# Split the last batch's large A load in two, give the PE a third load wait per trip, and rebalance the last B products between VectorE and TensorE

A Trainium2 kernel in Tile, reviewed for correctness before it was run.

## The reference

~~~python
import numpy as np
def setup_inputs():
    B, N = 8, 2176
    return {
        "a": np.random.randn(B, N, N).astype(np.float32),
        "b": np.random.randn(B, N, N).astype(np.float32),
    }
def reference(a, b):
    prod = np.matmul(a, b)
    traces = np.diagonal(prod, axis1=1, axis2=2).sum(axis=-1)
    return traces.astype(np.float32)
import numpy as _np_drawn
_drawn = setup_inputs
def setup_inputs():
    _np_drawn.random.seed(228853995)
    return _drawn()
~~~

## The kernel before

This version passed the check below.

~~~python
from contextlib import ExitStack
import concourse.bass as bass
import concourse.tile as tile
from concourse import mybir
from concourse._compat import with_exitstack
class Counted:
    def __init__(self, nc, name):
        self.sem, self.count = nc.alloc_semaphore(name), 0
    def by(self, ins, n=1):
        ins.then_inc(self.sem, n)
        self.count += n
        return self.count
@with_exitstack
def tile_matmul_trace_kernel(
    ctx: ExitStack,
    tc: tile.TileContext,
    a: bass.AP,
    b: bass.AP,
    out: bass.AP,
):
    nc = tc.nc
    P = 128
    BATCH, N, N2 = a.shape
    assert N == N2 and N % P == 0
    NT = N // P
    SIX, FIVE = 6, 5
    TWICE = 2 * SIX
    assert TWICE + FIVE == NT
    LAST = BATCH - 1
    bf16 = mybir.dt.bfloat16
    f32 = mybir.dt.float32
    MUL, ADD = mybir.AluOpType.mult, mybir.AluOpType.add
    SLOTS = 3
    HALF = 8 * P
    const = ctx.enter_context(tc.tile_pool(name="const", bufs=1))
    big = ctx.enter_context(tc.tile_pool(name="big", bufs=1))
    psum = ctx.enter_context(tc.tile_pool(name="psum", bufs=1, space=bass.MemoryType.PSUM))
    at = big.tile([P, NT, N], bf16, tag="at")
    a_six = big.tile([P, TWICE, N], bf16, tag="a_six")
    b_six = big.tile([P, TWICE, N], bf16, tag="b_six")
    five = big.tile([P, FIVE, N], bf16, tag="five")
    identity32 = const.tile([P, P], f32, tag="identity32")
    identity16 = const.tile([P, P], bf16, tag="identity16")
    ones = const.tile([P, 1], f32, tag="ones")
    sums = const.tile([P, 2 * LAST], f32, tag="sums")
    late = const.tile([P, 8], f32, tag="late")
    diagonal = const.tile([P, P], bf16, tag="diagonal")
    result = const.tile([P, BATCH], f32, tag="result")
    slots = [psum.tile([P, 8, P], f32, tag=f"aT{k}", name=f"aT{k}") for k in range(SLOTS)]
    trace_ps = psum.tile([P, P], f32, tag="trace")
    total = psum.tile([1, 2 * LAST + 1], f32, tag="total")
    groups = [(0, SIX), (SIX * P, SIX), (TWICE * P, FIVE)]
    def tiles_of(rows, start, m):
        words = rows.bitcast(f32)
        dst = at[:, :, start:start + P * m].rearrange("q v (p r) -> q v p r", r=m)
        pairs, singles = [], []
        for first, bm in groups:
            v = first // P
            if bm % 2 == 0:
                for t in range(bm // 2):
                    pairs.append((v + 2 * t, first // 2 + t, bm // 2))
            else:
                singles += [(v + r, first + r, bm) for r in range(bm)]
        for v, c0, step in pairs:
            yield (
                [(f32, r, words[:, r, c0:c0 + step * (P - 1) + 1:step]) for r in range(m)],
                dst[:, v:v + 2, :, :],
                lambda ps: ps[:, 0:m, :].bitcast(bf16).rearrange("q r (p s) -> q s p r", s=2),
            )
        each = 16 // m
        for at0 in range(0, len(singles), each):
            some = singles[at0:at0 + each]
            yield (
                [
                    (bf16, n * m + r, rows[:, r, c0:c0 + step * (P - 1) + 1:step])
                    for n, (_, c0, step) in enumerate(some) for r in range(m)
                ],
                dst[:, some[0][0]:some[0][0] + len(some), :, :],
                lambda ps, k=len(some): ps.bitcast(bf16).rearrange("q a b -> q (a b)")[
                    :, 0:k * m * P
                ].rearrange("q (n r p) -> q n p r", r=m, p=P),
            )
    six_tiles = [
        t for g in range(2)
        for t in tiles_of(a_six[:, g * SIX:(g + 1) * SIX, :], g * SIX * P, SIX)
    ]
    five_tiles = list(tiles_of(five, TWICE * P, FIVE))
    tiles = five_tiles + six_tiles
    EACH, HEAD = len(tiles), len(five_tiles)
    on_vector = [n for n in range(EACH) if n % 4 == 3]
    on_scalar = [n for n in range(EACH) if n % 4 != 3]
    def flat(t):
        return t.rearrange("p r k -> p (r k)")
    def six(src):
        return src[0:TWICE * P, :].rearrange("(g p r) k -> p g (r k)", g=2, r=SIX)
    def rows_of(src, start, m, r0, r1):
        return src[start:start + P * m, :].rearrange("(p r) k -> p (r k)", r=m)[:, r0 * N:r1 * N]
    by_twos = "p (g r) k -> p g (r k)"
    def last_b(v):
        if v < TWICE:
            return b_six[:, v, :]
        return five[:, v - TWICE, :]
    class Piece:
        def __init__(self, v0, v1, lo=0, hi=N):
            self.v0, self.v1, self.lo, self.hi = v0, v1, lo, hi
            t, base = (b_six, 0) if v0 < TWICE else (five, TWICE)
            start, m = next((s, m) for s, m in groups if s <= v0 * P < s + m * P)
            r0, r1 = v0 - start // P, v1 - start // P
            assert r1 <= m and (v1 - v0 == 1 or (lo, hi) == (0, N))
            self.dst = flat(t[:, v0 - base:v1 - base, :])[:, lo:hi + (v1 - v0 - 1) * N]
            src = b[LAST, start:start + P * m, :].rearrange("(p r) k -> p (r k)", r=m)
            self.src = src[:, r0 * N + lo:(r1 - 1) * N + hi]
    pieces = [
        Piece(TWICE, NT), Piece(0, 6), Piece(6, 8), Piece(8, 9), Piece(9, 10), Piece(10, 11),
        Piece(11, 12, 6 * P, N), Piece(11, 12, 2 * P, 6 * P), Piece(11, 12, 0, 2 * P),
    ]
    shares = [
        (0, N, 0), (0, N, 0), (0, 0, 7), (0, 0, 6), (0, 0, 6), (HALF, N, 2),
        (6 * P, 11 * P, 0), (0, 0, 0), (0, 0, 0),
    ]
    with tc.tile_critical(no_gpsimd_drain=True):
        def counted(name):
            return Counted(nc, name)
        first_row, unread = counted("first_row"), nc.alloc_semaphore("unread")
        d_a6, d_a5, d_b6, d_b5 = (counted(f"load_{x}") for x in ("a6", "a5", "b6", "b5"))
        d_late = [counted(f"late{n}") for n in range(len(pieces))]
        zeros, ready, cast = counted("zeros"), counted("ready"), counted("cast")
        moved, made = nc.alloc_semaphore("moved"), nc.alloc_semaphore("made")
        free = [nc.alloc_semaphore(f"free{k}") for k in range(SLOTS)]
        scalar_done, vector_done = counted("scalar_done"), counted("vector_done")
        product, early, added = counted("product"), counted("early"), counted("added")
        parts, summed, resulted = counted("parts"), counted("summed"), counted("resulted")
        stored, issued = counted("stored"), counted("issued")
        sp = nc.sync
        words = flat(b_six[:, 0:2, :].bitcast(f32))
        first_row.by(sp.dma_start(out=words, in_=rows_of(a[0], TWICE * P, FIVE, 0, 1)), 16)
        for n in range(BATCH):
            if n == 0:
                sp.wait_ge(cast.sem, 2)
            for load in (d_a5, d_a6):
                sp.wait_ge(load.sem, 16 * (n + 1))
                sp.sem_inc(moved)
        gp = nc.gpsimd
        def fetch(count, dst, src):
            count.by(gp.dma_start(out=dst, in_=src), 16)
        for n in range(BATCH):
            if n == 0:
                fetch(d_a5, flat(five[:, 1:, :]), rows_of(a[0], TWICE * P, FIVE, 1, FIVE))
                fetch(d_a6, a_six.rearrange(by_twos, g=2), six(a[0]))
                gp.wait_ge(zeros.sem, 2)
                for t in (identity32, identity16):
                    ready.by(gp.affine_select(
                        out=t, in_=t, compare_op=mybir.AluOpType.not_equal, fill=1.0, base=0,
                        pattern=[[-1, P]], channel_multiplier=1,
                    ))
            else:
                gp.wait_ge(product.sem, 2 * n - 1)
                fetch(d_a5, flat(five), rows_of(a[n], TWICE * P, FIVE, 0, FIVE))
                gp.wait_ge(made, EACH * n)
                fetch(d_a6, a_six.rearrange(by_twos, g=2), six(a[n]))
            gp.wait_ge(made, EACH * n + HEAD)
            if n < LAST:
                fetch(d_b5, flat(five), rows_of(b[n], TWICE * P, FIVE, 0, FIVE))
                if n == 0:
                    gp.wait_ge(cast.sem, 2)
                else:
                    gp.wait_ge(product.sem, 2 * n)
                fetch(d_b6, b_six.rearrange(by_twos, g=2), six(b[n]))
                continue
            for k, piece in enumerate(pieces):
                if k == 1:
                    gp.wait_ge(product.sem, 2 * n)
                fetch(d_late[k], piece.dst, piece.src)
        for _ in range(20):
            gp.sem_inc(unread)
        gp.drain()
        pe = nc.tensor
        pe.wait_ge(ready.sem, 3)
        for k in range(SLOTS):
            pe.sem_inc(free[k])
        with pe.Fori(0, BATCH):
            for n, (moves, _, _) in enumerate(tiles):
                if n in (0, HEAD):
                    pe.wait_ge(moved, 1).then_inc(moved, -1)
                ps = slots[n % SLOTS]
                pe.wait_ge(free[n % SLOTS], 1).then_inc(free[n % SLOTS], -1)
                for dtype, place, src in moves:
                    if dtype == f32:
                        last = pe.transpose(ps[:, place, :], src, identity32)
                    else:
                        ps16 = ps.bitcast(bf16).rearrange("q a b -> q (a b)")
                        last = pe.transpose(ps16[:, place * P:(place + 1) * P], src, identity16)
                last.then_inc(made, 1)
        pe.wait_ge(product.sem, 2 * LAST)
        early.by(pe.matmul(total[:, 0:2 * LAST], ones, sums, start=True, stop=True))
        pe.wait_ge(scalar_done.sem, BATCH)
        pe.wait_ge(vector_done.sem, BATCH)
        work = []
        for k, (piece, (lo, hi, more)) in enumerate(zip(pieces, shares)):
            mine = []
            for v in range(piece.v0, piece.v1):
                row = last_b(v)
                for c in range(piece.lo, piece.hi, P):
                    if not lo <= c < hi:
                        mine.append((k, at[:, v, c:c + P], row[:, c:c + P]))
            work += mine
            if more:
                x = at[:, piece.v1 - 1, :]
                work += [(k, x[:, 0:P], x[:, 0:4 * P])] * more
        waited, real = -1, [w for w in work if w[2].shape[-1] == P]
        for w in work:
            k, x, y = w
            if k != waited:
                pe.wait_ge(d_late[k].sem, 16)
                waited = k
            if y.shape[-1] == P:
                ins = pe.matmul(trace_ps, x, y, start=w is real[0], stop=w is real[-1])
            else:
                pe.matmul(slots[0][:, 0:4, :], x, y, start=True, stop=True)
        added.by(ins)
        middle = N // 2
        act = nc.scalar
        act.wait_ge(first_row.sem, 16)
        cast.by(act.copy(out=five[:, 0, :middle], in_=words[:, :middle]))
        for n in range(BATCH):
            for t in on_scalar:
                _, dst, view = tiles[t]
                if t == on_scalar[0] and n:
                    act.wait_ge(product.sem, 2 * n)
                act.wait_ge(made, EACH * n + t + 1)
                ins = act.copy(out=dst, in_=view(slots[t % SLOTS]))
                if t != on_scalar[-1]:
                    ins.then_inc(free[t % SLOTS], 1)
                else:
                    scalar_done.by(ins)
        dve = nc.vector
        ready.by(dve.memset(ones, 1.0))
        for t in (identity32, identity16):
            zeros.by(dve.memset(t, 0.0))
        dve.wait_ge(first_row.sem, 16)
        cast.by(dve.tensor_copy(out=five[:, 0, middle:], in_=words[:, middle:]))
        def multiply_reduce(x, y, acc, out=None):
            return dve.tensor_tensor_reduce(
                out=x if out is None else out, in0=x, in1=y, scale=1.0, scalar=0.0,
                op0=MUL, op1=ADD, accum_out=acc,
            )
        for n in range(BATCH):
            for t in on_vector:
                _, dst, view = tiles[t]
                if t == on_vector[0] and n:
                    dve.wait_ge(product.sem, 2 * n)
                dve.wait_ge(made, EACH * n + t + 1)
                ins = dve.tensor_copy(out=dst, in_=view(slots[t % SLOTS]))
                if t != on_vector[-1]:
                    ins.then_inc(free[t % SLOTS], 1)
                else:
                    vector_done.by(ins)
            dve.wait_ge(vector_done.sem, n + 1).then_inc(free[on_vector[-1] % SLOTS], 1)
            dve.wait_ge(scalar_done.sem, n + 1).then_inc(free[on_scalar[-1] % SLOTS], 1)
            if n == LAST:
                continue
            for k, (load, t, v0) in enumerate(((d_b5, five, TWICE), (d_b6, b_six, 0))):
                dve.wait_ge(load.sem, 16 * (n + 1))
                product.by(multiply_reduce(
                    flat(at[:, v0:v0 + t.shape[1], :]), flat(t), sums[:, 2 * n + k:2 * n + k + 1],
                ))
        dve.wait_ge(early.sem, 1)
        dve.reduce_sum(
            out=result[:1, 0:LAST],
            in_=total[:, 0:2 * LAST].rearrange("o (b n) -> o b n", n=2),
            axis=mybir.AxisListType.X,
        )
        cols = 0
        for k, (piece, (lo, hi, _)) in enumerate(zip(pieces, shares)):
            if hi > lo:
                dve.wait_ge(d_late[k].sem, 16)
                t, base = (b_six, 0) if piece.v0 < TWICE else (five, TWICE)
                if piece.v1 - piece.v0 > 1:
                    x = flat(at[:, piece.v0:piece.v1, :])
                    y = flat(t[:, piece.v0 - base:piece.v1 - base, :])
                else:
                    x, y = at[:, piece.v0, lo:hi], last_b(piece.v0)[:, lo:hi]
                parts.by(multiply_reduce(x, y, late[:, cols:cols + 1]))
                cols += 1
        dve.wait_ge(added.sem, 1)
        parts.by(multiply_reduce(identity32, trace_ps, late[:, cols:cols + 1], out=diagonal))
        cols += 1
        for c in range(cols):
            pe.wait_ge(parts.sem, c + 1)
            ins = pe.matmul(
                total[:, 2 * LAST:], ones, late[:, c:c + 1], start=c == 0, stop=c == cols - 1,
            )
        summed.by(ins)
        dve.wait_ge(summed.sem, 1)
        resulted.by(dve.tensor_copy(out=result[:1, LAST:], in_=total[:, 2 * LAST:]))
        sp.wait_ge(resulted.sem, 1)
        stored.by(sp.dma_start(
            out=out.rearrange("(a b) -> a b", a=1), in_=result[:1, :],
        ), 16)
        sp.wait_ge(stored.sem, 16)
_INS = ['a', 'b']
_OUTS = [((8,), 'float32')]
def kernel(**inputs):
    import numpy as _np
    import concourse.bacc as _bacc
    import concourse.tile as _tile
    from concourse import mybir as _mybir
    from concourse.bass_utils import run_bass_kernel_spmd as _run
    nc = _bacc.Bacc("TRN2", target_bir_lowering=False, num_devices=1)
    arrays, args = {}, []
    for name in _INS:
        a = _np.ascontiguousarray(inputs[name])
        if a.dtype.kind in "iu":
            a = a.astype(_np.int64)
        arrays[f"in_{name}_dram"] = a
        args.append(nc.dram_tensor(f"in_{name}_dram", a.shape, _mybir.dt.from_np(a.dtype), kind="ExternalInput").ap())
    for i, (shape, dtype) in enumerate(_OUTS):
        dt = _mybir.dt.from_np(_np.dtype(dtype))
        args.append(nc.dram_tensor(f"out_{i}_dram", shape, dt, kind="ExternalOutput").ap())
    with _tile.TileContext(nc) as tc:
        tile_matmul_trace_kernel(tc, *args)
    r = _run(nc, [arrays], core_ids=[0])
    got = tuple(r.results[0][f"out_{i}_dram"] for i in range(len(_OUTS)))
    return got[0]
~~~

## The change

The tail of the kernel is shortened. In the last batch the twelve-row `a` load becomes two six-row loads, so the transposes of the first half can start before the second half has landed; a third `moved` token per trip gates that second half. The final B pieces are shared out again: TensorE takes rows 3 to 5 and VectorE takes row 9. `shares` now counts columns across a whole multi-row piece, and the filler matmuls all read row 11, part of which nothing overwrites.

~~~diff
--- before.py
+++ after.py
@@ -86,8 +86,9 @@
     ]
     five_tiles = list(tiles_of(five, TWICE * P, FIVE))
     tiles = five_tiles + six_tiles
     EACH, HEAD = len(tiles), len(five_tiles)
+    NECK = HEAD + len(six_tiles) // 2
     on_vector = [n for n in range(EACH) if n % 4 == 3]
     on_scalar = [n for n in range(EACH) if n % 4 != 3]
     def flat(t):
         return t.rearrange("p r k -> p (r k)")
@@ -114,16 +115,17 @@
         Piece(TWICE, NT), Piece(0, 6), Piece(6, 8), Piece(8, 9), Piece(9, 10), Piece(10, 11),
         Piece(11, 12, 6 * P, N), Piece(11, 12, 2 * P, 6 * P), Piece(11, 12, 0, 2 * P),
     ]
     shares = [
-        (0, N, 0), (0, N, 0), (0, 0, 7), (0, 0, 6), (0, 0, 6), (HALF, N, 2),
+        (0, FIVE * N, 0), (0, 3 * N, 7), (0, 0, 7), (0, 0, 6), (0, N, 6), (HALF, N, 2),
         (6 * P, 11 * P, 0), (0, 0, 0), (0, 0, 0),
     ]
     with tc.tile_critical(no_gpsimd_drain=True):
         def counted(name):
             return Counted(nc, name)
         first_row, unread = counted("first_row"), nc.alloc_semaphore("unread")
         d_a6, d_a5, d_b6, d_b5 = (counted(f"load_{x}") for x in ("a6", "a5", "b6", "b5"))
+        d_a12 = counted("load_a12")
         d_late = [counted(f"late{n}") for n in range(len(pieces))]
         zeros, ready, cast = counted("zeros"), counted("ready"), counted("cast")
         moved, made = nc.alloc_semaphore("moved"), nc.alloc_semaphore("made")
         free = [nc.alloc_semaphore(f"free{k}") for k in range(SLOTS)]
@@ -136,11 +138,15 @@
         first_row.by(sp.dma_start(out=words, in_=rows_of(a[0], TWICE * P, FIVE, 0, 1)), 16)
         for n in range(BATCH):
             if n == 0:
                 sp.wait_ge(cast.sem, 2)
-            for load in (d_a5, d_a6):
-                sp.wait_ge(load.sem, 16 * (n + 1))
-                sp.sem_inc(moved)
+            sp.wait_ge(d_a5.sem, 16 * (n + 1))
+            sp.sem_inc(moved)
+            sp.wait_ge(d_a6.sem, 16 * (n + 1))
+            sp.sem_inc(moved)
+            if n == LAST:
+                sp.wait_ge(d_a12.sem, 16)
+            sp.sem_inc(moved)
         gp = nc.gpsimd
         def fetch(count, dst, src):
             count.by(gp.dma_start(out=dst, in_=src), 16)
         for n in range(BATCH):
@@ -156,9 +162,16 @@
             else:
                 gp.wait_ge(product.sem, 2 * n - 1)
                 fetch(d_a5, flat(five), rows_of(a[n], TWICE * P, FIVE, 0, FIVE))
                 gp.wait_ge(made, EACH * n)
-                fetch(d_a6, a_six.rearrange(by_twos, g=2), six(a[n]))
+                if n < LAST:
+                    fetch(d_a6, a_six.rearrange(by_twos, g=2), six(a[n]))
+                else:
+                    for g, load in enumerate((d_a6, d_a12)):
+                        fetch(
+                            load, flat(a_six[:, g * SIX:(g + 1) * SIX, :]),
+                            rows_of(a[n], g * SIX * P, SIX, 0, SIX),
+                        )
             gp.wait_ge(made, EACH * n + HEAD)
             if n < LAST:
                 fetch(d_b5, flat(five), rows_of(b[n], TWICE * P, FIVE, 0, FIVE))
                 if n == 0:
@@ -179,9 +192,9 @@
         for k in range(SLOTS):
             pe.sem_inc(free[k])
         with pe.Fori(0, BATCH):
             for n, (moves, _, _) in enumerate(tiles):
-                if n in (0, HEAD):
+                if n in (0, HEAD, NECK):
                     pe.wait_ge(moved, 1).then_inc(moved, -1)
                 ps = slots[n % SLOTS]
                 pe.wait_ge(free[n % SLOTS], 1).then_inc(free[n % SLOTS], -1)
                 for dtype, place, src in moves:
@@ -200,13 +213,13 @@
             mine = []
             for v in range(piece.v0, piece.v1):
                 row = last_b(v)
                 for c in range(piece.lo, piece.hi, P):
-                    if not lo <= c < hi:
+                    if not lo <= (v - piece.v0) * N + c < hi:
                         mine.append((k, at[:, v, c:c + P], row[:, c:c + P]))
             work += mine
             if more:
-                x = at[:, piece.v1 - 1, :]
+                x = at[:, TWICE - 1, :]
                 work += [(k, x[:, 0:P], x[:, 0:4 * P])] * more
         waited, real = -1, [w for w in work if w[2].shape[-1] == P]
         for w in work:
             k, x, y = w
@@ -274,13 +287,10 @@
         for k, (piece, (lo, hi, _)) in enumerate(zip(pieces, shares)):
             if hi > lo:
                 dve.wait_ge(d_late[k].sem, 16)
                 t, base = (b_six, 0) if piece.v0 < TWICE else (five, TWICE)
-                if piece.v1 - piece.v0 > 1:
-                    x = flat(at[:, piece.v0:piece.v1, :])
-                    y = flat(t[:, piece.v0 - base:piece.v1 - base, :])
-                else:
-                    x, y = at[:, piece.v0, lo:hi], last_b(piece.v0)[:, lo:hi]
+                x = flat(at[:, piece.v0:piece.v1, :])[:, lo:hi]
+                y = flat(t[:, piece.v0 - base:piece.v1 - base, :])[:, lo:hi]
                 parts.by(multiply_reduce(x, y, late[:, cols:cols + 1]))
                 cols += 1
         dve.wait_ge(added.sem, 1)
         parts.by(multiply_reduce(identity32, trace_ps, late[:, cols:cols + 1], out=diagonal))
~~~

## The check

The check is the build for the chip, then a run in the instruction-level simulator with its race detector on. The run must end, and the outputs must be finite and agree with the reference within bounds. The ways it can end:

A. it passes
B. a data race: two accesses to the same memory (SBUF, PSUM or DRAM) that nothing orders
C. a semaphore race: a wait that different increments can meet, or an increment or clear that is not ordered with a wait and can change what the wait sees
D. deadlock or hang: instructions wait on each other for ever, whether the build finds the cycle, the simulator stops, or the run times out
E. NaN or inf turns up in an output or on the way
F. wrong values: finite, but they differ from the reference by more than the check allows
G. a read of memory that was never written or still holds another tile's data, or an access out of bounds
H. the build refuses the kernel: no space, an operand or instruction that the hardware rules do not allow, or a check of the builder such as low-precision accumulation
I. the chip stops the program with an error

## The review, before the run

**`moved` tokens.** This is the main protocol change.
- `five_tiles` has 6 pair tiles and 2 single tiles, so `HEAD` = 8. Each six-row group gives 6 + 3 = 9 tiles, so `EACH` = 26 and `NECK` = 17. Tile 17 is the first one that reads `a_six[:, 6:12, :]`.
- Per trip, PE takes three tokens (`if n in (0, HEAD, NECK)`) and SP gives three. Over 8 trips that is 24 against 24.
- For `n < LAST`, tokens 2 and 3 both follow `sp.wait_ge(d_a6.sem, 16 * (n + 1))`, which covers all twelve rows. For `LAST`, token 3 follows `sp.wait_ge(d_a12.sem, 16)`.
- Only SP increments `moved`, and in program order, so token 2 can never stand in for token 3.
- Token 1 of trip n+1 cannot come early. Its load waits for `product >= 2n+1`, which needs every copy of trip n and so comes after PE has passed `NECK`.
- What is new is that, for `n < LAST`, two `sp.sem_inc(moved)` run back to back. The earlier version already left SP's second increment unordered with PE's first decrement, and repeated increments of one semaphore already occur in `gp.sem_inc(unread)`.

**Split load.** `d_a6` still receives 16 per batch, 128 in total, and `d_a12` receives 16 once. `rows_of(a[n], g * SIX * P, SIX, 0, SIX)` gives the `(p r)` layout that `six()` gave for each `g`, and the destinations are `a_six` rows 0–5 and 6–11. Both loads follow `gp.wait_ge(made, EACH * n)`, so no earlier transpose is still reading `a_six`. The shape matches the existing `Piece(0, 6)` DMA. GpSimd issues both before it waits for `EACH * n + HEAD`, so no cycle arises.

**Coverage of the last B.**
- Piece 0: VectorE takes rows 12–16 through `(0, FIVE * N)`.
- Piece 1: VectorE takes rows 0–2 and PE takes rows 3–5. The test `(v - piece.v0) * N + c` is block-aligned because N = 17·128.
- Pieces 2 and 3: PE takes rows 6, 7 and 8. Piece 4: VectorE takes row 9.
- Row 10: PE takes 0–1023 and VectorE takes 1024–2175.
- Row 11: VectorE takes 768–1407. PE takes 1408–2175, then 256–767, then 0–255.

Nothing is missed or counted twice. The VectorE slices `flat(...)[:, lo:hi]` use the same offsets, and for single-row pieces they equal the old slices.

**In-place products against PE reads.** `multiply_reduce` writes its product over `x` in `at`. VectorE therefore overwrites rows 0–2, 9, 12–16, row 10 from 1024 and row 11 at 768–1407, and no real matmul reads those bytes. The old filler operand, row `piece.v1 - 1`, would have been row 9 for piece 4, which VectorE now writes. `x = at[:, TWICE - 1, :]` reads only row 11, columns 0–511, which stay untouched. All of `at` is ready once PE passes `scalar_done` and `vector_done`.

**B buffers.** PE now reads rows 3–5 of `b_six` after `pe.wait_ge(d_late[1].sem, 16)`. VectorE waits on the same count. The refill still follows `product >= 14`.

**PSUM.** Three slots of two banks plus `trace` and `total` fill the eight banks. Fillers fill one bank of `slots[0]`, whose last reader, tile 24 on ScalarE, precedes `scalar_done`. By the Trainium skill's PSUM page, a starting matmul clears only its own bank's written bits, so the fillers do not disturb `trace_ps`. `real[0]` is now a piece 1 block and carries the only `start`.

**Final counts.** VectorE produces five partial columns (pieces 0, 1, 4, 5, 6) plus the diagonal one. That is 6 of the 8 columns of `late`, with six `parts` increments and six waits. No unwritten column is read.

**Numerics.** The bf16 operands and fp32 accumulation are unchanged; only the split between engines moves.

**Least trusted place.** The double token on `moved` with PE's decrement, and how the race detector treats it. One producer, in-order issue and balanced counts support it.

Chances: A 88%, B 3%, C 4%, D 2%, E 0.5%, F 1%, G 0.5%, H 0.5%, I 0.5%.

Forecast: A.

## The result

The version passed the check. It also gave the right result on a Trainium2 chip.

## An earlier try

An earlier version of this change failed with a data race:

~~~text
RaceCondition: Single-core race (core 0)
READ(at_64) without proper synchronization with prior op WRITE(at_64) which is DVE instruction #86, but this READ is only synchronized with DVE instructions through #80.
Prior Instruction I-1100 : DVE TENSOR_TENSOR_REDUCE wait:S[late4]>=16 out=[dt.bfloat16@at_64_set+19584:[[36992, 128], [1, 2176]], dt.float32@late_72_set+2:[[8, 128], [1, 1]]] in=[dt.bfloat16@at_64_set+19584:[[36992, 128], [1, 2176]], dt.bfloat16@b_six_66_set+19584:[[26112, 128], [1, 2176]], 0, 1] isa_opcode=174 verify=True op_name=TENSOR_TENSOR_REDUCE rd1_en=True subdim=0 shape=CustomDveShape.TTSS imm2=0.0 row=1 perf_max=0 stateful=False 
Current Instruction I-580 :  PE Matmult wait:S[late4]>=16 out=[dt.float32@aT0_75_set:[[1024, 128], [1, 512]]] in=[dt.bfloat16@at_64_set+19584:[[36992, 128], [1, 512]], dt.bfloat16@at_64_set+19584:[[36992, 128], [1, 128]]] start_tensor_calc=True stop_tensor_calc=True tile_size=(128, 128) tile_position=(0, 0) 
Prior Instruction Traceback:
Current Instruction Traceback:
~~~

From that version to this one:

~~~diff
--- before.py
+++ after.py
@@ -218,7 +218,7 @@
                         mine.append((k, at[:, v, c:c + P], row[:, c:c + P]))
             work += mine
             if more:
-                x = at[:, piece.v1 - 1, :]
+                x = at[:, TWICE - 1, :]
                 work += [(k, x[:, 0:P], x[:, 0:4 * P])] * more
         waited, real = -1, [w for w in work if w[2].shape[-1] == P]
         for w in work:
~~~

## Which parts matter

Each of these was run through the same check:

- the change without its part at lines 140 to 142 (from `for load in (d_a5, d_a6):`) of the kernel before: deadlocked ("DeadlockException: Deadlock detected! / simulate(): machine quiescent with 14 timeline(s) still parked — deadlock: /   core 0 I-130: parked on SemWait { wait: SyncWait { sync_type: semaphore, id: 126, ant_name: Some("product"), wait_mode: sem_ge_imm, wait_value: Some(1), wait_reg: None }, receive_overhead_ns: 8 }")

## Why

The riskiest place is the filler operand. VectorE's products overwrite their first input: `multiply_reduce` writes to `x` when `out` is None. The new share `(0, N, 6)` makes VectorE multiply piece 4, which is row 9, in place. It also leaves six filler matmuls on that piece.

With the old operand `at[:, piece.v1 - 1, :]`, those fillers read row 9 too. The earlier try failed there. The report names a VectorE write at `at_64_set+19584`, and 19584 is 9 · 2176. It also names a PE read at the same offset. Both instructions wait for `late4`, which orders each after the load and neither after the other.

The final line `x = at[:, TWICE - 1, :]` reads row 11, columns 0 to 511. VectorE's share of row 11 is 768 to 1407. The one-line difference between the two versions decides this place. Row 9 under the kernel before was safe only because piece 4's share was then `(0, 0, 6)`, with no VectorE part.

The second place is the `moved` count. A trip has 8 + 9 + 9 = 26 tiles, and PE takes a token at tiles 0, 8 and 17. SP gives three tokens per trip.

The run without the SP change deadlocked, parked on `product` with `wait_value: Some(1)`. The only wait in the code for that value is GpSimd's `gp.wait_ge(product.sem, 2 * n - 1)` at n = 1. Counting shows the ring:
- SP gives two tokens in the first trip, and its next waits for `d_a5` at 32.
- The load that would raise `d_a5` waits for `product` at 1.
- `product` needs every copy of the first trip, and PE stops at tile 17 for the missing token.

The third place is the split load. `d_a6` reaches 128 when rows 0 to 5 have landed, and `d_a12` alone covers rows 6 to 11. SP waits for it before the last token of the last trip. Without that wait, tiles 17 to 25 could read rows still in flight (not run).

Separate semaphores matter as well. The Trainium skill's DMA page says that two transfers in flight on one semaphore can satisfy a wait before the first has fully landed. One shared count with a wait for the first half would have had that fault (not run).

The fourth place is the column arithmetic. Piece 1 has share `(0, 3 * N, 7)`. The test `lo <= (v - piece.v0) * N + c < hi` gives PE rows 3 to 5, and the slice `[:, lo:hi]` gives VectorE rows 0 to 2.
- The old test `lo <= c < hi` would have been true for every column, so PE would have taken none of piece 1 and rows 3 to 5 would have been lost (not run).
- The old whole-piece operand would have made VectorE overwrite rows that PE reads, and count them twice (not run).

The remaining counts are even. Five pieces plus the diagonal give six `parts` increments, six waits and six of the eight columns of `late`.

The evidence does not show the size of any speed gain. It also does not isolate the third token's `d_a12` wait or the column test, since no run removed only those.

## On a chip

A simulator pass leaves open whether real timing keeps transfers and engines as ordered as the model does; the skill's DMA page describes early completions filling a shared count on the chip, and the code avoids that by giving `d_a6` and `d_a12` separate semaphores. Here the chip run also gave the right result, but it does not probe other timings.

## The review in hindsight

The forecast was right. The step that decided it is under "In-place products against PE reads": "The old filler operand, row `piece.v1 - 1`, would have been row 9 for piece 4, which VectorE now writes." That is exactly the pair of accesses on which the earlier try failed, and the review closed it by checking row 11's columns 0 to 511 against the share 768 to 1407.

The token count of 24 against 24 is likewise borne out by the deadlock when SP's part is left out.

One argument is weak. The review cites `gp.sem_inc(unread)` as a precedent for repeated increments, but nothing in the code waits on `unread`, so it says little about increments that meet a wait. The stronger grounds were the ones beside it: SP is the only producer and gives its tokens in program order.

## What to carry to other kernels

When work moves between engines and one of them writes its result over its input, list every other read of those bytes again, including dummy work whose results are never used. A wait that both engines share on the load does not order them against each other. When a consumer gains a token wait inside a loop, count tokens per trip on both sides, because one missing token can stall the first trip. When one load is split into transfers that are in flight together and awaited separately, give each transfer its own semaphore.
